# One more seven-product pair in the output projection, and forget-gate key sums broadcast through DRAM instead of PE transposes

A Trainium2 kernel in Tile, reviewed for correctness before it was run.

## The reference

~~~python
import jax, jax.numpy as jnp
from jax import lax
import numpy as np
D_MODEL = 2048
BATCH = 1
SEQ = 256
DEPTH = 1
HEAD_DIM = 128
N_FOX = 6
N_SB = 6
N_MEM = 4
N_MEM_TOK = 256
D_FF = 5632
CONV_W = 3
BLOCK_Q = 128
N_BRANCH = 3
EPS = 1e-6
FOX_W = N_FOX * HEAD_DIM
SB_W = N_SB * HEAD_DIM
MEM_W = N_MEM * HEAD_DIM
IN_COLS = 3 * FOX_W + N_FOX + 3 * SB_W + MEM_W + N_BRANCH * D_MODEL
kernel_name = 'fox_stickbreak_memory_gated_hybrid'
def rms_norm(t, g):
    tf = t.astype(jnp.float32)
    y = tf * lax.rsqrt(jnp.mean(tf * tf, axis=-1, keepdims=True) + EPS)
    return (y * g.astype(jnp.float32)).astype(t.dtype)
def split_heads(t, n):
    b, s, _ = t.shape
    return t.reshape(b, s, n, HEAD_DIM).transpose(0, 2, 1, 3)
def merge_heads(t):
    b, h, s, d = t.shape
    return t.transpose(0, 2, 1, 3).reshape(b, s, h * d)
def to_blocks(t):
    b, h, s = t.shape[:3]
    nb = s // BLOCK_Q
    t = t.reshape((b, h, nb, BLOCK_Q) + t.shape[3:])
    return jnp.moveaxis(t, 2, 0)
def from_blocks(t):
    nb, b, h, q, d = t.shape
    return jnp.moveaxis(t, 0, 2).reshape(b, h, nb * q, d)
def forgetting_attention(q, k, v, log_f):
    s_len = q.shape[2]
    scale = HEAD_DIM ** -0.5
    c = jnp.cumsum(log_f, axis=-1)
    key_pos = jnp.arange(s_len)
    def block(args):
        q_blk, c_blk, i = args
        q_pos = i * BLOCK_Q + jnp.arange(BLOCK_Q)
        s = jnp.einsum('bhqd,bhkd->bhqk', q_blk, k).astype(jnp.float32) * scale
        s = s + c_blk[..., :, None] - c[..., None, :]
        s = jnp.where(key_pos[None, :] <= q_pos[:, None], s, -jnp.inf)
        p = jax.nn.softmax(s, axis=-1)
        return jnp.einsum('bhqk,bhkd->bhqd', p.astype(v.dtype), v)
    nb = s_len // BLOCK_Q
    out = lax.map(block, (to_blocks(q), to_blocks(c), jnp.arange(nb)))
    return from_blocks(out)
def stick_breaking_attention(q, k, v):
    s_len = q.shape[2]
    scale = HEAD_DIM ** -0.5
    key_pos = jnp.arange(s_len)
    def block(args):
        q_blk, i = args
        q_pos = i * BLOCK_Q + jnp.arange(BLOCK_Q)
        z = jnp.einsum('bhqd,bhkd->bhqk', q_blk, k).astype(jnp.float32) * scale
        before = key_pos[None, :] < q_pos[:, None]
        log_beta = jax.nn.log_sigmoid(z)
        log_1m = jnp.where(before, log_beta - z, 0.0)
        log_remain = lax.cumsum(log_1m, axis=log_1m.ndim - 1, reverse=True) - log_1m
        a = jnp.where(before, jnp.exp(log_beta + log_remain), 0.0)
        return jnp.einsum('bhqk,bhkd->bhqd', a.astype(v.dtype), v)
    nb = s_len // BLOCK_Q
    out = lax.map(block, (to_blocks(q), jnp.arange(nb)))
    return from_blocks(out)
def memory_attention(q, k, v):
    s = jnp.einsum('bhqd,bhmd->bhqm', q, k).astype(jnp.float32) * (HEAD_DIM ** -0.5)
    p = jax.nn.softmax(s, axis=-1)
    return jnp.einsum('bhqm,bhmd->bhqd', p.astype(v.dtype), v)
def causal_depthwise_conv(u, w, b):
    c = u.shape[-1]
    y = lax.conv_general_dilated(u, w[:, None, :], window_strides=(1,),
                                 padding=[(CONV_W - 1, 0)],
                                 dimension_numbers=('NWC', 'WIO', 'NWC'),
                                 feature_group_count=c)
    return y + b
def setup_inputs(seed: int = 0) -> dict:
    key = jax.random.key(seed)
    ks = jax.random.split(key, 24)
    f32 = jnp.float32
    nrm = lambda k, shape, fan_in: jax.random.normal(k, shape, f32) * (fan_in ** -0.5)
    gain = lambda k, shape: 1.0 + 0.05 * jax.random.normal(k, shape, f32)
    x = jax.random.normal(ks[0], (BATCH, SEQ, D_MODEL), f32)
    mem = jax.random.normal(ks[1], (BATCH, N_MEM_TOK, D_MODEL), f32)
    b_forget = (jnp.linspace(1.0, 6.0, N_FOX, dtype=f32)[None, :]
                + 0.1 * jax.random.normal(ks[4], (DEPTH, N_FOX), f32))
    return {
        'x': x,
        'mem': mem,
        'g_mix': gain(ks[2], (DEPTH, D_MODEL)),
        'w_in': nrm(ks[3], (DEPTH, D_MODEL, IN_COLS), D_MODEL),
        'b_forget': b_forget,
        'g_q_fox': gain(ks[5], (DEPTH, HEAD_DIM)),
        'g_k_fox': gain(ks[6], (DEPTH, HEAD_DIM)),
        'g_mem': gain(ks[7], (DEPTH, D_MODEL)),
        'w_mem_kv': nrm(ks[8], (DEPTH, D_MODEL, 2 * MEM_W), D_MODEL),
        'g_q_mem': gain(ks[9], (DEPTH, HEAD_DIM)),
        'g_k_mem': gain(ks[10], (DEPTH, HEAD_DIM)),
        'w_br_fox': nrm(ks[11], (DEPTH, FOX_W, D_MODEL), FOX_W),
        'w_br_sb': nrm(ks[12], (DEPTH, SB_W, D_MODEL), SB_W),
        'w_br_mem': nrm(ks[13], (DEPTH, MEM_W, D_MODEL), MEM_W),
        'b_gate': 0.01 * jax.random.normal(ks[14], (DEPTH, N_BRANCH, D_MODEL), f32),
        'w_out': nrm(ks[15], (DEPTH, D_MODEL, D_MODEL), D_MODEL),
        'g_ffn': gain(ks[16], (DEPTH, D_MODEL)),
        'w_up': nrm(ks[17], (DEPTH, D_MODEL, 2 * D_FF), D_MODEL),
        'conv_w': nrm(ks[18], (DEPTH, CONV_W, 2 * D_FF), CONV_W),
        'conv_b': 0.01 * jax.random.normal(ks[19], (DEPTH, 2 * D_FF), f32),
        'w_down': nrm(ks[20], (DEPTH, D_FF, D_MODEL), D_FF),
    }
def reference(x, mem, g_mix, w_in, b_forget, g_q_fox, g_k_fox, g_mem, w_mem_kv,
              g_q_mem, g_k_mem, w_br_fox, w_br_sb, w_br_mem, b_gate, w_out,
              g_ffn, w_up, conv_w, conv_b, w_down):
    b, s, _ = x.shape
    cuts = np.cumsum([FOX_W, FOX_W, FOX_W, N_FOX, SB_W, SB_W, SB_W, MEM_W]).tolist()
    for l in range(DEPTH):
        h = rms_norm(x, g_mix[l])
        proj = h @ w_in[l]
        fq, fk, fv, f_logit, sq, sk, sv, mq, gates = jnp.split(proj, cuts, axis=-1)
        qa = rms_norm(split_heads(fq, N_FOX), g_q_fox[l])
        ka = rms_norm(split_heads(fk, N_FOX), g_k_fox[l])
        va = split_heads(fv, N_FOX)
        log_f = jax.nn.log_sigmoid(f_logit.astype(jnp.float32) + b_forget[l].astype(jnp.float32))
        o_fox = merge_heads(forgetting_attention(qa, ka, va, log_f.transpose(0, 2, 1)))
        o_sb = merge_heads(stick_breaking_attention(split_heads(sq, N_SB), split_heads(sk, N_SB),
                                                    split_heads(sv, N_SB)))
        mkv = rms_norm(mem, g_mem[l]) @ w_mem_kv[l]
        mk, mv = jnp.split(mkv, 2, axis=-1)
        qm = rms_norm(split_heads(mq, N_MEM), g_q_mem[l])
        km = rms_norm(split_heads(mk, N_MEM), g_k_mem[l])
        o_mem = merge_heads(memory_attention(qm, km, split_heads(mv, N_MEM)))
        g = jax.nn.sigmoid(gates.reshape(b, s, N_BRANCH, D_MODEL) + b_gate[l])
        merged = (g[:, :, 0] * (o_fox @ w_br_fox[l])
                  + g[:, :, 1] * (o_sb @ w_br_sb[l])
                  + g[:, :, 2] * (o_mem @ w_br_mem[l]))
        x = x + merged @ w_out[l]
        h2 = rms_norm(x, g_ffn[l])
        u = causal_depthwise_conv(h2 @ w_up[l], conv_w[l], conv_b[l])
        u_gate, u_val = jnp.split(u, 2, axis=-1)
        x = x + (jax.nn.silu(u_gate) * u_val) @ w_down[l]
    return x
_drawn_inputs = setup_inputs
def setup_inputs(seed=0):
    import zlib
    import numpy as np
    out = dict(_drawn_inputs(seed))
    spreads = {}
    factors = {'g_q_fox': 6.513,
     'g_k_fox': 7.273,
     'g_mem': 8.0,
     'g_q_mem': 8.0,
     'g_k_mem': 8.0,
     'b_gate': 8.0,
     'conv_b': 29.339,
     'g_ffn': 5.923}
    for name, (base, spread) in spreads.items():
        noise = np.random.default_rng([zlib.crc32(name.encode()), seed]).standard_normal(out[name].shape)
        drawn = base * np.exp(spread * noise) if base else spread * noise
        out[name] = __import__('jax').numpy.asarray(drawn.astype(out[name].dtype))
    for name, factor in factors.items():
        out[name] = (out[name] * factor).astype(out[name].dtype)
    return out
~~~

## The kernel before

This version passed the check below.

Parts that the change does not touch are left out, as marked.

~~~python
from collections import deque
from contextlib import ExitStack
import concourse.bass as bass
import concourse.tile as tile
from concourse import mybir
from concourse.masks import make_identity
from concourse._compat import with_exitstack
F32 = mybir.dt.float32
F32R = mybir.dt.float32r
AF = mybir.ActivationFunctionType
ALU = mybir.AluOpType
AX = mybir.AxisListType
P = 128
S = 256
NT = S // P
D = 2048
KT = D // P
HD = 128
N_FOX, N_SB, N_MEM = 6, 6, 4
FOX_W, SB_W, MEM_W = N_FOX * HD, N_SB * HD, N_MEM * HD
D_FF = 5632
FT = D_FF // P
EPS = 1e-6
SCALE = HD ** -0.5
NEG = -3.0e38
C_LOGIT = 3 * FOX_W
C_SB = C_LOGIT + N_FOX
C_MQ = C_SB + 3 * SB_W
C_GATE = C_MQ + MEM_W
PIECE = 1024
WBUFS = 4
SBUFS = 4
BLOCKS = 14
GS = 3
PF = 6
DU = 22
@with_exitstack
def hybrid_block(
    ctx: ExitStack,
    tc: tile.TileContext,
    x: bass.AP,
    mem: bass.AP,
    g_mix: bass.AP,
    w_in: bass.AP,
# ... lines 45 to 62 left out
):
    nc = tc.nc
    nc.scalar.preload_act_table_set("natural_log_exp_and_others")
    cst = ctx.enter_context(tc.tile_pool(name="cst", bufs=1))
    wp = ctx.enter_context(tc.tile_pool(name="wp", bufs=WBUFS))
    xt_pool = ctx.enter_context(tc.tile_pool(name="xt_pool", bufs=1))
    sm = ctx.enter_context(tc.tile_pool(name="sm", bufs=4))
    idle = cst.tile([P, 448], mybir.dt.bfloat16, name="idle")
    nc.vector.memset(idle, 0.0)
    sm_pad = sm.tile([P, 160], F32, tag="pad", bufs=1, name="sm_pad")
    nc.gpsimd.memset(sm_pad, 0.0)
    pp = ctx.enter_context(tc.tile_pool(name="pp", bufs=8, space=bass.MemoryType.PSUM))
    def bank(name):
        return pp.tile([P, 512], F32, tag="bank", name=name)
# ... lines 77 to 82 left out
    waiting, active, window = deque(), [], [2]
    def later(gen):
        waiting.append(gen)
    background = []
    def tick(beside=True):
        if beside:
            for g in background:
                next(g, None)
        while waiting and len(active) < window[0]:
            active.append([waiting.popleft(), 0])
        for a in list(active):
            if a[1] > 0:
# ... lines 95 to 100 left out
    issued = set()
    def until(*names):
        while not issued.issuperset(names):
            yield
# ... lines 105 to 111 left out
    def piece(src, a, n, name):
        raw = wp.tile([P, PIECE], F32, tag="raw", name=f"raw_{name}")
        hi = wp.tile([P, PIECE], F32R, tag="hi", bufs=SBUFS, name=f"hi_{name}")
        lo = wp.tile([P, PIECE], F32R, tag="lo", bufs=SBUFS, name=f"lo_{name}")
# ... lines 116 to 123 left out
    def passes(o, xk, t, wh, wl, first, last):
# ... lines 125 to 128 left out
        pin(nc.tensor.matmul(o, lhsT=xh, rhs=wl, start=False, stop=last))
    def product(x_of, w, nk, n0, n, name):
        ps = [bank(f"{name}_{t}") for t in range(NT)]
        wv = w.rearrange("(k p) n -> p k n", p=P)
        for k in range(0, nk, 2):
# ... lines 134 to 138 left out
            for j, t in order:
                xk = x_of(k + j)
                xs_ = xk[:, t * P : (t + 1) * P], xk[:, S + t * P : S + (t + 1) * P]
                three(ps[t][:, :n], *xs_, (wh[:, j], wl[:, j]), k + j == 0, k + j == nk - 1)
            tick()
        return ps
    def split_to(dst, src):
        nc.scalar.copy(dst[..., :S], src)
        nc.vector.tensor_tensor(dst[..., S:], src, dst[..., :S].bitcast(F32), ALU.subtract)
    def split_scaled(dsts, srcs, gs):
        for dst, src, g in zip(dsts, srcs, gs):
            pin(nc.scalar.activation(dst[:, :S], src, AF.Copy, scale=g))
        for dst, src, g in zip(dsts, srcs, gs):
            pin(
                nc.vector.scalar_tensor_tensor(
                    dst[:, S:], src, g, dst[:, :S].bitcast(F32), ALU.mult, ALU.subtract
                )
            )
    def transposed(dst, src, g, k, name, n=2):
        ps = bank(f"{name}_{k}")
        for j in range(n):
            for t in range(NT):
                pin(
                    nc.tensor.transpose(
                        ps[:, j * S + t * P : j * S + (t + 1) * P], src[:, t, (k + j) * P : (k + j + 1) * P], ident
                    )
                )
        js = range(n)
        split_scaled([dst(k + j) for j in js], [ps[:, j * S : (j + 1) * S] for j in js], [g(k + j) for j in js])
    def k_tiles(name):
        most = xt_pool.tile([P, KT - 2, 2 * S], F32R, tag="xt", name=name)
        rest = []
        def at(k):
            if k < KT - 2:
                return most[:, k]
            if not rest:
                rest.append(xt_pool.tile([P, 2, 2 * S], F32R, tag="xu", name=f"{name}_rest"))
            return rest[0][:, k - KT + 2]
        at.pair = lambda p: most[:, 2 * p : 2 * p + 2]
        return at
    o_plans = ("eessesse", "eessesse")
    g_plans = (("", "esesesee", "esesesee"), ("esesesee", "esesesee", "esesesee"))
    d_plans = (
        "efefefef" + "sef" * 4 + "ssefsfssfssee",
        "efefef" + "sss" + "esss" * 3 + "ssee",
    )
    T1, T3, T4, T2 = range(4)
    FS2, FS4, FS3, FS1 = range(4)
    in_order = tc.keep_in_program_order
    dram = ctx.enter_context(tc.tile_pool(name="dram", bufs=1, space=bass.MemoryType.DRAM))
    by_k = lambda w: w[0].rearrange("(k p) n -> p k n", p=P)
    sums_of = {}
    ordered = [False]
    halves = deque(
        (name, by_k(w), nb, pr, h)
        for name, w, plans in (("o", w_out, o_plans), ("d", w_down, d_plans))
        for nb, plan in enumerate(plans)
        for pr in range(plan.count("s"))
        for h in range(2)
    )
    def sums_in(w):
        both = w[:, 1:2].to_broadcast([P, 2, w.shape[2]])
        in_order(nc.vector.tensor_tensor(w[:, 0:2], w[:, 0:4:3], both, ALU.add))
        in_order(nc.vector.tensor_tensor(w[:, T2], w[:, T1], w[:, T2], ALU.add))
        in_order(nc.vector.tensor_tensor(w[:, T4], w[:, T2], w[:, T4], ALU.add))
    def kept_for(name, nb, pr):
        if (name, nb, pr) not in sums_of:
            at = f"kept_{name}{nb}_{pr}"
            sums_of[name, nb, pr] = dram.tile([P, 4, 512], F32, tag=at, name=at)
        return sums_of[name, nb, pr]
    def half_sums(staging, period, add, store, end):
        while halves and end not in issued:
            name, wv, nb, pr, h = halves.popleft()
            kept = kept_for(name, nb, pr)
            w = staging(f"pre_{name}{nb}_{pr}_{h}").rearrange("p (i c) -> p i c", i=4)
            n0 = nb * PIECE + h * 256
            for n in range(2):
                in_order(
                    nc.sync.dma_start(
                        w.rearrange("p (k n) c -> p k n c", k=2)[:, :, n],
                        wv[:, 2 * pr : 2 * pr + 2, n0 + n * 512 : n0 + n * 512 + 256],
                    )
                )
            for _ in range(add):
                yield
            sums_in(w)
            for _ in range(store - add):
                yield
            in_order(nc.sync.dma_start(kept[:, :, h * 256 : (h + 1) * 256], w))
            for _ in range(period - store):
                yield
    def pair_sums_ahead(staging, period, add, store, most=99, delay=0):
        due = deque()
        clock = 0
        for _ in range(delay):
            yield
        def step():
            while due and due[0][0] <= clock:
                _, kept, w = due.popleft()
                in_order(nc.sync.dma_start(kept, w))
        while len(halves) > 1 and halves[0][-1] == 0 and most:
            most -= 1
            name, wv, nb, pr, _ = halves.popleft()
            halves.popleft()
            kept = kept_for(name, nb, pr)
            w = staging(f"pre_{name}{nb}_{pr}")
            in_order(
                nc.sync.dma_start(
                    w.rearrange("p (k c) -> p k c", k=2), wv[:, 2 * pr : 2 * pr + 2, nb * PIECE : (nb + 1) * PIECE]
                )
            )
            w = w.rearrange("p (i c) -> p i c", i=4)
            due.append((clock + store, kept, w))
            for t in range(period):
                if t == add:
                    sums_in(w)
                step()
                clock += 1
                yield
        while due:
            step()
            clock += 1
            yield
    def parts(src, name):
        n = src.shape[1]
        hi = wp.tile([P, PIECE], F32R, tag="hi", bufs=SBUFS, name=f"hi_{name}")
        lo = wp.tile([P, PIECE], F32R, tag="lo", bufs=SBUFS, name=f"lo_{name}")
        nc.scalar.copy(hi[:, :n], src)
        nc.vector.tensor_tensor(lo[:, :n], src, hi[:, :n].bitcast(F32), ALU.subtract)
        return [(hi[:, i : i + 512], lo[:, i : i + 512]) for i in range(0, n, 512)]
    def three(o, ah, al, w, first=False, last=False):
        fix = in_order if ordered[0] else lambda ins: ins
        fix(nc.tensor.matmul(o, lhsT=ah, rhs=w[0], start=first, stop=False))
        fix(nc.tensor.matmul(o, lhsT=al, rhs=w[0], start=False, stop=False))
        fix(nc.tensor.matmul(o, lhsT=ah, rhs=w[1], start=False, stop=last))
    def pair_sums(pair, w, groups):
        v = pair.bitcast(F32).rearrange("p k (l c) -> p k l c", l=2)
        wa, wr = w if isinstance(w, tuple) else (w[:, :512], w[:, 512:])
        a, r = (half.rearrange("p (i q) -> p i q", i=4) for half in (wa, wr))
        nc.vector.tensor_tensor(wa.rearrange("p (k c) -> p k c", k=2), v[:, :, 0], v[:, :, 1], ALU.add)
        a10 = a[:, 1:2].to_broadcast([P, 2, P])
        nc.vector.tensor_tensor(r[:, FS3 : FS1 + 1], a[:, 0:4:3], a10, ALU.subtract)
        nc.vector.scalar_tensor_tensor(r[:, FS2], r[:, FS1], -1.0, a[:, 0], ALU.mult, ALU.subtract)
        nc.vector.tensor_tensor(r[:, FS4], r[:, FS2], a[:, 2], ALU.add)
        for dst, which in groups:
            nc.scalar.copy(dst[..., 0, :], r[:, which])
        for dst, which in groups:
            nc.vector.tensor_tensor(dst[..., 1, :], r[:, which], dst[..., 0, :].bitcast(F32), ALU.subtract)
    def gather(n0, Y, w):
        yield 1
        xr = lambda t, n: xres[:, t, n0 + n * 512 : n0 + (n + 1) * 512]
        w = w(f"e_{n0}")
        e, f = w[:, :512], w[:, 512:]
        nc.scalar.copy(e, Y[0])
        nc.vector.tensor_tensor(xr(0, 0), xr(0, 0), Y[0], ALU.add)
        nc.vector.tensor_tensor(e, e, Y[1], ALU.add)
        yield
        nc.vector.tensor_tensor(f, e, Y[2], ALU.add)
        nc.vector.tensor_tensor(xr(0, 1), xr(0, 1), f, ALU.subtract)
        yield
        nc.vector.tensor_tensor(f, e, Y[3], ALU.add)
# ... lines 300 to 303 left out
    def blocked(name, w, nb, n0, plan, pair, sums, raw_tile, t4_tile, gathered, ready=None, form=None, apart=None):
        wv = by_k(w)
        X = [[bank(f"x{name}{nb}_{t}_{n}") for n in range(2)] for t in range(NT)]
        Y = []
# ... lines 308 to 318 left out
        go_on = lambda: tick(beside=name != "g")
        def eight(p, first, last):
            by_bank = last and apart is not None
            w = []
# ... lines 323 to 373 left out
        def seven_here(p, first, last):
# ... lines 375 to 381 left out
            T1w, T3w = parts(t13, f"t_{name}{nb}_{2 * p}")
            three(Y[2], *f_of(p, FS1), T1w, first, last)
            three(Y[3], *f_of(p, FS3), T3w, first, last)
            T4w, T2w = parts(t42, f"t_{name}{nb}_{2 * p + 1}")
            three(X[1][0], *a_of(p, 1, 1), T4w)
            three(Y[1], *f_of(p, FS2), T2w, first, last)
            go_on()
        by_seven = seven_here if name == "g" else seven
        ahead = {}
        s, e = 0, ns
        for i, c in enumerate(plan):
            if c == "s":
                if s == 0:
                    if ready:
                        ready()
                    Y += [bank(f"y{name}{nb}_{j}") for j in range(4)]
                by_seven(s, s == 0, s == ns - 1)
                s += 1
                if s == ns:
                    later(gathered(n0, Y))
            elif c == "f":
                form()
            else:
                eight(e, i == 0, i == len(plan) - 1)
                e += 1
            if name == "g" and plan[i + 1 : i + 2] == "s":
                ahead[s] = prepared(s)
        finish()
        return X
    ident = cst.tile([P, P], F32, name="ident")
    make_identity(nc, ident)
    xres = cst.tile([P, NT, D], F32, tag="xres", name="xres")
    xv = x[0].rearrange("(t p) d -> p t d", p=P)
    mv = mem[0].rearrange("(t p) d -> p t d", p=P)
    memres = xt_pool.tile([P, NT, D], F32, tag="xt", name="memres")
    all_rows = cst.tile([2 * KT + 4, 2, P], F32, tag="rows", name="all_rows")
# ... lines 418 to 424 left out
    def to_columns(rows, dst, name):
        n = rows.shape[0]
        ps = bank(f"cols_{name}")
        nc.tensor.transpose(ps[:, :n], rows, ident[:n, :n])
        pin(nc.vector.tensor_copy(dst, ps[:, :n]))
    tiles_of = lambda g: g.rearrange("(k p) -> k p", p=P)
    def mem_piece(k, n=2):
        pin(nc.sync.dma_start(memres[:, :, k * P : (k + n) * P], mv[:, :, k * P : (k + n) * P]))
    rows_mem = load_rows(nc.scalar, [(tiles_of(g_mem[0]), KT)], "mem")
    mem_piece(0, 1)
    bfor = cst.tile([P, N_FOX], F32, name="bfor")
    ones_r = cst.tile([P, P], F32R, name="ones_r")
    ones = ones_r.bitcast(F32)
    nc.gpsimd.memset(ones, 1.0)
    upto = cst.tile([P, P], F32, name="upto")
    nc.gpsimd.affine_select(
        upto, ones, pattern=[[1, P]], compare_op=ALU.is_ge, fill=0.0, base=0, channel_multiplier=-1
    )
    after_r = cst.tile([P, P], F32R, name="after_r")
# ... lines 444 to 446 left out
    qscale = cst.tile([P, 1], F32, name="qscale")
    nc.vector.memset(qscale, SCALE)
    keep_busy(7)
    gmem_c = cst.tile([P, KT], F32, name="gmem_c")
    to_columns(rows_mem, gmem_c, "mem")
    gmix_c = cst.tile([P, 2 * KT + 4], F32, name="gmix_c")
# ... lines 453 to 455 left out
    gh = cst.tile([P, 4], F32, name="gh")
    taps = cst.tile([P, 4, 2 * FT], F32, tag="taps", name="taps")
# ... lines 458 to 480 left out
    def rsqrt_mean(dst, ss, n, count, name):
        a = sm.tile([P, 16], F32, tag="nwa", name=f"nwa_{name}")
        t = sm.tile([P, 16], F32, tag="nwt", name=f"nwt_{name}")
        y = sm.tile([P, 16], F32, tag="nwy", name=f"nwy_{name}")
# ... lines 485 to 491 left out
    def junk(name):
        return sm.tile([P, 512], F32, tag="junk", bufs=2, name=name)
# ... lines 494 to 501 left out
    def row_rstd(dst, ss, name):
        tot = sm.tile([P, NT], F32, tag="tot", name=f"tot_{name}")
        nc.vector.tensor_reduce(tot, ss, AX.X, ALU.add)
        rsqrt_mean(dst, tot, NT, D, name)
    scales = cst.tile([P, 4, NT], F32, name="scales")
    rstd, rneg, rstd_m, rstd_f = (scales[:, i] for i in range(4))
    ssm = cst.tile([P, NT, 4], F32, name="ssm")
    ssx = cst.tile([P, NT, 4], F32, name="ssx")
    ssf = cst.tile([P, NT, 4], F32, name="ssf")
    mix = ctx.enter_context(ExitStack())
    op = mix.enter_context(tc.tile_pool(name="op", bufs=1))
    bp = mix.enter_context(tc.tile_pool(name="bp", bufs=BLOCKS))
    gp = mix.enter_context(tc.tile_pool(name="gp", bufs=3))
    def block(name, dt=F32):
        return bp.tile([P, 1024], dt, tag="blk", name=name)
    def heads_of(b):
        return b.rearrange("p (h s) -> p h s", h=4)
    def rows_of(b):
        return b.rearrange("p (t n) -> p t n", t=NT)
    def plain_heads(ps, rs, name):
# ... lines 522 to 525 left out
    def norm_heads(ps, rs, name):
        y = plain_heads(ps, rs, name)
        ss = sm.tile([P, NT * 4], F32, tag="hss", name=f"hss_{name}")
# ... lines 529 to 534 left out
        r = sm.tile([P, NT * 4], F32, tag="hr", name=f"hr_{name}")
# ... lines 536 to 560 left out
    memT = op.tile([P, KT, 2 * S], F32R, tag="ot", name="memT")
# ... lines 562 to 589 left out
    def kv_tiles(k):
        return [
            wp.tile([P, PIECE], dt, tag=tag, bufs=n, name=f"{tag}_kv{k}")
# ... lines 593 to 602 left out
    for k in range(KT):
# ... lines 604 to 620 left out
        kv_part(k, 1, *w.pop(k)[1])
        for _ in range(0 if k < 3 else 1 if k < 8 else 3):
            if squares:
                j, t = squares.popleft()
                square_part(ssm, memres, j, "m", (t,))
        if k == 8:
# ... lines 627 to 631 left out
    finish()
    kmT = heads_of(block("kmT"))
    y = norm_heads(kv[0], rstd_m, "mk")
    vm = rows_of(block("vm"))
    for t in range(NT):
        nc.scalar.activation(vm[:, t], kv[1][t], AF.Copy, scale=rstd_m[:, t : t + 1])
    later(x_squares())
    later(heads_T(y, kmT, (gh[:, 3:4], gh[:, 3:4]), 2, "mk"))
    proj = lambda n0, n, name: product(xT, w_in[0], KT, n0, n, name)
    oT = op.tile([P, N_FOX + N_SB + N_MEM, 2 * S], F32R, tag="ot", name="oT")
    def softmax_rows(dst, src, name):
        nm = sm.tile([P, 1], F32, tag="nm", name=f"nm_{name}")
        nc.vector.tensor_reduce(nm, src, AX.X, ALU.max, negate=True)
        rs = sm.tile([P, 1], F32, tag="rs", name=f"rs_{name}")
        nc.scalar.activation(dst, src, AF.Exp, bias=nm, accum_out=rs)
        nc.vector.reciprocal(rs, rs)
        nc.vector.tensor_scalar(dst, dst, rs, None, ALU.mult)
    def weighted(pT, v, h, oh, o):
        c = slice((h % 4) * HD, (h % 4 + 1) * HD)
        vh = v[h // 4]
        nc.tensor.matmul(o[:, :S], lhsT=vh[:, 0, c], rhs=pT[:, :S], start=True, stop=False)
        nc.tensor.matmul(o[:, P:S], lhsT=vh[:, 1, c], rhs=pT[:, S : S + P], start=False, stop=True)
        split_to(oT[:, oh, :], o[:, :S])
    ps = proj(C_MQ, MEM_W, "mq")
    finish()
    staged = cst.tile([P, 2, 2 * PIECE], F32, tag="xres", name="staged")
    turn = [0]
    def in_turn(name):
        turn[0] += 1
        return staged[:, turn[0] % 2]
    background.append(pair_sums_ahead(in_turn, PF, 3, 7, most=13))
    qm = heads_of(block("qm"))
    y = norm_heads(ps, rstd, "mq")
    later(heads_T(y, qm, (gh[:, 2:3], gh[:, 2:3]), 2, "mq"))
    def mem_head(h):
        yield from until("mk", "mq")
        b = block(f"sm_{h}")
        s = b[:, : NT * S].rearrange("p (i s) -> p i s", i=NT)
        pT = b[:, NT * S :].rearrange("p (j s) -> p j s", j=NT)
        sp = bank(f"spm_{h}")
        for i in range(NT):
            nc.tensor.matmul(
                sp[:, i * S : (i + 1) * S], lhsT=qm[:, h, i * P : (i + 1) * P], rhs=kmT[:, h], start=True, stop=True
            )
        for i in range(NT):
            softmax_rows(s[:, i], sp[:, i * S : (i + 1) * S], f"m{h}_{i}")
        yield 3
        tp = bank(f"tpm_{h}")
        for i in range(NT):
            for j in range(NT):
                nc.tensor.transpose(tp[:, j * S + i * P : j * S + (i + 1) * P], s[:, i, j * P : (j + 1) * P], ident)
        nc.vector.tensor_copy(b[:, NT * S :], tp)
        yield
        for j in range(NT):
            nc.tensor.matmul(
                sp[:, :S], lhsT=vm[:, j, h * HD : (h + 1) * HD], rhs=pT[:, j], start=j == 0, stop=j == NT - 1
            )
        split_to(oT[:, N_FOX + N_SB + h, :], sp[:, :S])
    qk = [None] * 3
    vf = [None] * 2
    for c in range(3):
        ps = proj(c * 512, 512, f"f{c}")
        qk[c] = heads_of(block(f"qk_fox{c}"))
        y = norm_heads(ps, rstd, f"f{c}")
        gs = [gh[:, 0:1] if 4 * c + 2 * pr < N_FOX else gh[:, 1:2] for pr in range(2)]
        if c == 0:
            for h in range(N_MEM):
                later(mem_head(h))
        later(heads_T(y, qk[c], gs, 2, f"f{c}"))
    ps = proj(1536, 512, "f3")
    vf[0] = rows_of(block("vf0"))
    for t in range(NT):
        nc.scalar.activation(vf[0][:, t], ps[t], AF.Copy, scale=rstd[:, t : t + 1])
    ps = proj(2048, 262, "f4")
    vf[1] = rows_of(block("vf1"))
    logits = cst.tile([P, 4, NT * N_FOX], F32, name="logits").rearrange("p i (t h) -> p i t h", t=NT)
    fl, lf, ab, cq = (logits[:, i] for i in range(4))
    for t in range(NT):
        nc.scalar.activation(vf[1][:, t, :256], ps[t][:, :256], AF.Copy, scale=rstd[:, t : t + 1])
        nc.vector.scalar_tensor_tensor(
            fl[:, t], ps[t][:, 256:262], rstd[:, t : t + 1], bfor, ALU.mult, ALU.add
        )
    nc.scalar.activation(ab, fl, AF.Abs)
    nc.scalar.activation(ab, ab, AF.Exp, scale=-1.0)
    nc.scalar.activation(ab, ab, AF.Ln, bias=1.0)
    nc.vector.scalar_tensor_tensor(lf, fl, 0.0, ab, ALU.min, ALU.subtract)
    def running_sums():
        yield 2
        cps = bank("cps")
        nc.tensor.matmul(cps[:, :N_FOX], lhsT=upto, rhs=lf[:, 0], start=True, stop=True)
        nc.tensor.matmul(cps[:, 8 : 8 + N_FOX], lhsT=ones, rhs=lf[:, 0], start=True, stop=False)
        nc.tensor.matmul(cps[:, 8 : 8 + N_FOX], lhsT=upto, rhs=lf[:, 1], start=False, stop=True)
        nc.vector.tensor_copy(cq[:, 0], cps[:, :N_FOX])
        nc.vector.tensor_copy(cq[:, 1], cps[:, 8 : 8 + N_FOX])
        issued.add("sums")
    def fox_head(h):
        yield from until("sums", "f0", "f1", "f2")
        q, k = qk[h // 4][:, h % 4], qk[(N_FOX + h) // 4][:, (N_FOX + h) % 4]
        b = block(f"fx_{h}")
        cb = b[:, :S].rearrange("p (j s) -> p j s", j=NT)
        ck = b[:, S : 2 * S]
        s = (b[:, 2 * S : 2 * S + P], b[:, 2 * S + P : 3 * S + P])
        pT = b[:, : 3 * P]
        nc.vector.tensor_copy(cb, cq[:, :, h : h + 1].to_broadcast([P, NT, P]))
        yield
        A = bank(f"fa_{h}")
        B = bank(f"fb_{h}")
        for j in range(NT):
            nc.tensor.transpose(A[:, j * P : (j + 1) * P], cb[:, j], ident)
        nc.tensor.matmul(B[:, :P], lhsT=q[:, :P], rhs=k[:, :P], start=True, stop=True)
        nc.tensor.matmul(A[:, S:], lhsT=q[:, P:], rhs=k, start=True, stop=True)
        nc.scalar.copy(ck, A[:, :S])
        for i, sp in enumerate((B[:, :P], A[:, S:])):
            nk = (i + 1) * P
            nc.vector.scalar_tensor_tensor(s[i], sp, cq[:, i, h : h + 1], ck[:, :nk], ALU.add, ALU.subtract)
            nc.gpsimd.affine_select(
                s[i][:, nk - P :], s[i][:, nk - P :], pattern=[[-1, P]], compare_op=ALU.is_ge,
                fill=NEG, base=0, channel_multiplier=1,
            )
            softmax_rows(s[i], s[i], f"f{h}_{i}")
        yield 3
        tp = B[:, P:]
        nc.tensor.transpose(tp[:, :P], s[0], ident)
        nc.tensor.transpose(tp[:, P : 2 * P], s[1][:, :P], ident)
        nc.tensor.transpose(tp[:, 2 * P :], s[1][:, P:], ident)
        nc.vector.tensor_copy(pT, tp)
        yield
        weighted(pT, vf, h, h, A)
    later(running_sums())
    for h in range(N_FOX):
        later(fox_head(h))
    qs = [None] * 3
    vs = [None] * 2
    for c in range(3):
        ps = proj(C_SB + c * 512, 512, f"s{c}")
        qs[c] = heads_of(block(f"qk_sb{c}"))
        y = plain_heads(ps, rstd, f"s{c}")
        gs = [qscale if 4 * c + 2 * pr < N_SB else None for pr in range(2)]
        later(heads_T(y, qs[c], gs, 0, f"s{c}"))
    W3 = 3 * P
    def diagonal(a):
        for c in (0, S):
            nc.gpsimd.affine_select(
                a[:, c : c + P], a[:, c : c + P], pattern=[[1, P]], compare_op=ALU.is_gt,
                fill=0.0, base=0, channel_multiplier=-1,
            )
    def sb_head(h):
        yield from until("s0", "s1", "s2")
        q, k = qs[h // 4][:, h % 4], qs[(N_SB + h) // 4][:, (N_SB + h) % 4]
        b = block(f"sb_{h}")
        lb, l1 = b[:, :W3], b[:, W3 : 2 * W3]
        Z = bank(f"z_{h}")
# ... lines 784 to 786 left out
        nc.scalar.activation(lb, z, AF.Abs)
        nc.scalar.activation(lb, lb, AF.Exp, scale=-1.0)
        nc.scalar.activation(lb, lb, AF.Ln, bias=1.0)
        nc.vector.scalar_tensor_tensor(lb, z, 0.0, lb, ALU.min, ALU.subtract)
        nc.vector.tensor_tensor(l1, lb, z, ALU.subtract)
        diagonal(l1)
        yield 2
        parts_of = block(f"ls_{h}", F32R).rearrange("p (i c) -> p i c", i=2)
        ls = [parts_of[:, i, :W3] for i in range(2)]
        nc.scalar.copy(ls[0], l1)
        nc.vector.tensor_tensor(ls[1], l1, ls[0].bitcast(F32), ALU.subtract)
        yield 1
# ... lines 799 to 817 left out
    ps = proj(C_SB + 2048, 256, "s4")
    vs[1] = rows_of(block("vs1"))
    for t in range(NT):
        nc.scalar.activation(vs[1][:, t, :256], ps[t][:, :256], AF.Copy, scale=rstd[:, t : t + 1])
    issued.add("vs1")
    for g in background:
        deque(g, 0)
    background.clear()
    xs = cst.tile([P, GS, 4, 2, P], F32R, tag="xres", name="xs")
    def x_sums():
        for _ in range(4):
            yield
        for p in range(GS):
            pair_sums(xT.pair(p), (junk(f"xa_{p}"), junk(f"xr_{p}")), [(xs[:, p], slice(0, 4))])
            for _ in range(3):
                yield
    background.append(x_sums())
    background.append(
        half_sums(lambda name: gp.tile([P, 1024], F32, tag="pre", bufs=1, name=name), 8, 2, 5, "merged")
    )
    mT = [None] * (KT // 2)
    branches = ((w_br_fox, 0, N_FOX, 0), (w_br_mem, N_FOX + N_SB, N_MEM, 2), (w_br_sb, N_FOX, N_SB, 1))
    def merged_T(acc, n):
        yield 1
        for pr in range(2):
            m = block(f"mT_{n}_{pr}", F32R).rearrange("p (j s) -> p j s", j=2)
            tp = bank(f"mt_{n}_{pr}")
            for j in range(2):
                for t in range(NT):
                    c = (2 * pr + j) * P
                    nc.tensor.transpose(tp[:, j * S + t * P : j * S + (t + 1) * P], acc[:, t, c : c + P], ident)
            split_to(m, tp.rearrange("p (j s) -> p j s", j=2))
            mT[2 * n + pr] = m
            yield
    ms = {}
    def merged_sums():
        yield 1
        for p in range(o_plans[0].count("s")):
            ms[p] = block(f"ms_{p}", F32R).rearrange("p (f l q) -> p f l q", f=4, l=2)
            pair_sums(mT[p], block(f"mw_{p}"), [(ms[p], slice(0, 4))])
            yield 3
    raw_g = lambda name: wp.tile([P, PIECE], F32, tag="raw", name=name)
    def sigmoids(tiles):
        for v in tiles:
            in_order(nc.scalar.activation(v, v, AF.Sigmoid))
            yield
    ordered[0] = True
    for m in range(2):
        gate = []
        for b, plan in enumerate(g_plans[m]):
            g, bias = [], []
            def biases(m=m, b=b, bias=bias):
                for n in (2 * m, 2 * m + 1):
                    bias.append(gp.tile([P, 512], F32, tag="bg", name=f"bg_{n}_{b}"))
                    nc.sync.dma_start(bias[-1], b_gate[0, b, n * 512 : (n + 1) * 512].partition_broadcast(P))
            def gathered(n0, Y, m=m, b=b, g=g, bias=bias):
                w = block(f"gw_{m}_{b}")
                g += [rows_of(block(f"g_{m}_{b}_{n}")) for n in range(2)]
                e, f = w[:, :512], w[:, 512:]
                scaled = lambda dst, src, c, n: nc.vector.scalar_tensor_tensor(
                    dst, src, c, bias[n], ALU.mult, ALU.add
                )
                nc.scalar.copy(e, Y[0])
                scaled(g[0][:, 0], Y[0], rstd[:, 0:1], 0)
                nc.vector.tensor_tensor(e, e, Y[1], ALU.add)
                yield
                nc.vector.tensor_tensor(f, e, Y[2], ALU.add)
                scaled(g[1][:, 0], f, rneg[:, 0:1], 1)
                nc.vector.tensor_tensor(f, e, Y[3], ALU.add)
                scaled(g[0][:, 1], f, rstd[:, 1:2], 0)
                yield
                nc.vector.tensor_tensor(f, f, Y[2], ALU.add)
                scaled(g[1][:, 1], f, rneg[:, 1:2], 1)
            def ready():
                finish()
                if "heads" not in issued:
                    issued.add("heads")
                    window[0] = 2
                    later(sigmoids(gate[0] + gate[1]))
# ... lines 897 to 909 left out
            X = blocked(
# ... lines 911 to 918 left out
        for n in range(2):
            acc = gate[branches[0][3]][n]
            for i, (w, k0, nk, b) in enumerate(branches):
                ps = product(lambda k: oT[:, k0 + k], w[0], nk, (2 * m + n) * 512, 512, f"b{2 * m + n}_{b}")
                if (m, n, i) == (1, 0, 1):
                    xres = cst.tile([P, NT, D], F32, tag="xres", name="xres_again")
                    for t in range(NT):
                        nc.sync.dma_start(xres[:, t], xv[:, t])
                for t in range(NT):
                    g = gate[b][n]
                    if i == 0:
                        nc.vector.tensor_tensor(acc[:, t], g[:, t], ps[t], ALU.mult)
                    else:
                        nc.vector.tensor_tensor(g[:, t], g[:, t], ps[t], ALU.mult)
                        nc.vector.tensor_tensor(acc[:, t], acc[:, t], g[:, t], ALU.add)
            later(merged_T(acc, 2 * m + n))
    ordered[0] = False
    hT = k_tiles("hT")
    rbc = cst.tile([P, S], F32, tag="rbc", name="rbc")
    def hidden_T(n):
# ... lines 939 to 943 left out
        if n == 3:
            row_rstd(rstd_f, ssf, "f")
            row = dram.tile([NT, P], F32, tag="rstd_row", name="rstd_row")
            nc.gpsimd.dma_start(row.rearrange("t p -> p t"), rstd_f)
            nc.gpsimd.dma_start(rbc, row.rearrange("t p -> (t p)").partition_broadcast(P))
    issued.add("merged")
    loads = [0]
    def raw_tile(name, own):
        loads[0] += 1
        at = loads[0] % (WBUFS + 2) if loads[0] > 10 else 0
        if at < WBUFS:
            return wp.tile([P, PIECE], F32, tag="raw", name=name)
        if at == WBUFS:
            return own(name)
        return xt_pool.tile([P, PIECE], F32, tag="xu", name=name)
    raw_o = lambda name: raw_tile(name, lambda name: gp.tile([P, PIECE], F32, tag="pre", bufs=1, name=name))
    t4_o = (junk, lambda name: block(name)[:, :512])
    for nb, plan in enumerate(o_plans):
        X = blocked(
            "o", w_out, nb, nb * PIECE, plan, lambda p, j: mT[p][:, j], lambda p, f: ms[p][:, f], raw_o, t4_o[nb],
            lambda n0, Y: gather(n0, Y, block),
        )
        for n in range(2):
            for t in range(NT):
                o = xres[:, t, nb * PIECE + n * 512 : nb * PIECE + (n + 1) * 512]
                nc.vector.tensor_tensor(o, o, X[t][n], ALU.add)
            later(hidden_T(2 * nb + n))
    assert all(next(g, None) is None for g in background)
    background.clear()
    mix.close()
    ff = ctx.enter_context(tc.tile_pool(name="ff", bufs=1))
    FA = FT - 4
    aT = ff.tile([P, FA, 2 * S], F32R, bufs=1, name="aT")
    ends = []
    ends_tile = lambda name, dt: ff.tile([P, 2, PIECE], dt, tag="ends", bufs=1, name=name)
    background.append(
        pair_sums_ahead(lambda name: ends_tile(name, F32).rearrange("p i c -> p (i c)"), 8, 1, 5, delay=DU)
    )
    def a_pair(p):
        if p < FA // 2:
            return aT[:, 2 * p : 2 * p + 2]
        if not ends:
            ends.append(ends_tile("a_ends", F32R).rearrange("p i (k c) -> p i k c", k=2))
        return ends[0][:, p - FA // 2]
    uv = ctx.enter_context(ExitStack())
    cp = uv.enter_context(tc.tile_pool(name="cp", bufs=2))
    upv = w_up[0].rearrange("(k p) n -> p k n", p=P)
    pads = []
    def padded():
        for i in range(2):
            u = cp.tile([P, S + 2], F32, bufs=1, name=f"u_{i}")
            nc.vector.memset(u[:, 0:2], 0.0)
            pads.append(u)
    ys = {}
    def out_of(ps, dst):
# ... lines 999 to 1001 left out
    def y_tile(f, s):
        return cp.tile([P, S], F32, tag="y", bufs=6, name=f"y_{f}_{s}")
# ... lines 1004 to 1021 left out
    def conv(ps, f, s):
        taken(out_of(ps, cp.tile([P, S], F32, tag="cr", bufs=2, name=f"cr_{f}_{s}")), None, f, s)
# ... lines 1024 to 1067 left out
    def place(shape, dt, tag, name):
        if not dn:
            uv.close()
            dn.append(ctx.enter_context(tc.tile_pool(name="dn", bufs=1)))
        return dn[0].tile(shape, dt, tag=tag, name=name)
    ov = out[0].rearrange("(t p) d -> p t d", p=P)
    N0, N1 = (plan.count("s") for plan in d_plans)
    sf = xt_pool.tile([P, 28, 2, P], F32R, tag="xt", name="sf")
# ... lines 1076 to 1090 left out
    def form():
        p = formed[0]
        formed[0] += 1
        if p == 9:
            sf_rest.extend(cst.tile([P, 2, P], F32R, tag=tag, name=f"sf_{tag}") for tag in ("rbc", "taps", "rows"))
# ... lines 1096 to 1105 left out
    for nb, plan in enumerate(d_plans):
        apart = [] if nb == 1 else None
        X = blocked(
# ... lines 1109 to 1123 left out
_INS = [
# ... lines 1125 to 1127 left out
_OUTS = [((1, 256, 2048), 'float32')]
def kernel(**inputs):
# ... lines 1130 to 1136 left out
    for name in _INS:
        a = _np.ascontiguousarray(inputs[name])
        arrays[f"in_{name}_dram"] = a
        args.append(nc.dram_tensor(f"in_{name}_dram", a.shape, _mybir.dt.from_np(a.dtype), kind="ExternalInput").ap())
    for i, (shape, dtype) in enumerate(_OUTS):
        dt = _mybir.dt.from_np(_np.dtype(dtype))
        args.append(nc.dram_tensor(f"out_{i}_dram", shape, dt, kind="ExternalOutput").ap())
# ... lines 1144 to 1149 left out
~~~

## The change

The output projection moves a fifth row pair (pair 6) of each column block from eight products to the seven-product scheme. Its weight sums are prepared earlier by a new generator `first_sums` and by a denser `pair_sums_ahead` period. The activation sums for pair 6 are kept in the slot that `oT` leaves free. The fox heads no longer build their key-side cumulative sums with transposes and a PSUM copy: `running_sums` writes them to DRAM once and reads them back broadcast over all partitions. The `f4` projection moves ahead of `f3` so that this round trip overlaps with compute.

~~~diff
--- before.py
+++ after.py
@@ -1,6 +1,7 @@
 from collections import deque
 from contextlib import ExitStack
+from itertools import cycle
 import concourse.bass as bass
 import concourse.tile as tile
 from concourse import mybir
 from concourse.masks import make_identity
@@ -31,9 +32,9 @@
 WBUFS = 4
 SBUFS = 4
 BLOCKS = 14
 GS = 3
-PF = 6
+PF = (6, 5)
 DU = 22
 @with_exitstack
 def hybrid_block(
     ctx: ExitStack,
@@ -175,9 +176,9 @@
                 rest.append(xt_pool.tile([P, 2, 2 * S], F32R, tag="xu", name=f"{name}_rest"))
             return rest[0][:, k - KT + 2]
         at.pair = lambda p: most[:, 2 * p : 2 * p + 2]
         return at
-    o_plans = ("eessesse", "eessesse")
+    o_plans = ("eessssse", "eessssse")
     g_plans = (("", "esesesee", "esesesee"), ("esesesee", "esesesee", "esesesee"))
     d_plans = (
         "efefefef" + "sef" * 4 + "ssefsfssfssee",
         "efefef" + "sss" + "esss" * 3 + "ssee",
@@ -186,15 +187,17 @@
     FS2, FS4, FS3, FS1 = range(4)
     in_order = tc.keep_in_program_order
     dram = ctx.enter_context(tc.tile_pool(name="dram", bufs=1, space=bass.MemoryType.DRAM))
     by_k = lambda w: w[0].rearrange("(k p) n -> p k n", p=P)
+    o_sevens = (0, 1, 2, 3, 6)
+    pairs = lambda name, n: o_sevens if name == "o" else range(n)
     sums_of = {}
     ordered = [False]
     halves = deque(
         (name, by_k(w), nb, pr, h)
         for name, w, plans in (("o", w_out, o_plans), ("d", w_down, d_plans))
         for nb, plan in enumerate(plans)
-        for pr in range(plan.count("s"))
+        for pr in pairs(name, plan.count("s"))
         for h in range(2)
     )
     def sums_in(w):
         both = w[:, 1:2].to_broadcast([P, 2, w.shape[2]])
@@ -235,8 +238,9 @@
         def step():
             while due and due[0][0] <= clock:
                 _, kept, w = due.popleft()
                 in_order(nc.sync.dma_start(kept, w))
+        periods = cycle(period if isinstance(period, tuple) else (period,))
         while len(halves) > 1 and halves[0][-1] == 0 and most:
             most -= 1
             name, wv, nb, pr, _ = halves.popleft()
             halves.popleft()
@@ -248,17 +252,43 @@
                 )
             )
             w = w.rearrange("p (i c) -> p i c", i=4)
             due.append((clock + store, kept, w))
-            for t in range(period):
+            for t in range(next(periods)):
                 if t == add:
                     sums_in(w)
                 step()
                 clock += 1
                 yield
         while due:
             step()
             clock += 1
+            yield
+    def first_sums():
+        name, wv, nb, pr, _ = halves.popleft()
+        halves.popleft()
+        kept = kept_for(name, nb, pr)
+        two = []
+        for h in range(2):
+            w = block(f"pre_{name}{nb}_{pr}_{h}").rearrange("p (i c) -> p i c", i=4)
+            two.append(w)
+            n0 = nb * PIECE + h * 256
+            for n in range(2):
+                in_order(
+                    nc.sync.dma_start(
+                        w.rearrange("p (k n) c -> p k n c", k=2)[:, :, n],
+                        wv[:, 2 * pr : 2 * pr + 2, n0 + n * 512 : n0 + n * 512 + 256],
+                    )
+                )
+            yield
+            yield
+        for w in two:
+            sums_in(w)
+            yield
+        for _ in range(3):
+            yield
+        for h, w in enumerate(two):
+            in_order(nc.sync.dma_start(kept[:, :, h * 256 : (h + 1) * 256], w))
             yield
     def parts(src, name):
         n = src.shape[1]
         hi = wp.tile([P, PIECE], F32R, tag="hi", bufs=SBUFS, name=f"hi_{name}")
@@ -387,23 +417,25 @@
             three(Y[1], *f_of(p, FS2), T2w, first, last)
             go_on()
         by_seven = seven_here if name == "g" else seven
         ahead = {}
-        s, e = 0, ns
+        s, e = 0, 0
+        sp = pairs(name, ns)
+        ep = [p for p in range(len(plan) - plan.count("f")) if p not in sp]
         for i, c in enumerate(plan):
             if c == "s":
                 if s == 0:
                     if ready:
                         ready()
                     Y += [bank(f"y{name}{nb}_{j}") for j in range(4)]
-                by_seven(s, s == 0, s == ns - 1)
+                by_seven(sp[s], s == 0, s == ns - 1)
                 s += 1
                 if s == ns:
                     later(gathered(n0, Y))
             elif c == "f":
                 form()
             else:
-                eight(e, i == 0, i == len(plan) - 1)
+                eight(ep[e], i == 0, i == len(plan) - 1)
                 e += 1
             if name == "g" and plan[i + 1 : i + 2] == "s":
                 ahead[s] = prepared(s)
         finish()
@@ -651,16 +683,17 @@
         vh = v[h // 4]
         nc.tensor.matmul(o[:, :S], lhsT=vh[:, 0, c], rhs=pT[:, :S], start=True, stop=False)
         nc.tensor.matmul(o[:, P:S], lhsT=vh[:, 1, c], rhs=pT[:, S : S + P], start=False, stop=True)
         split_to(oT[:, oh, :], o[:, :S])
+    background.append(first_sums())
     ps = proj(C_MQ, MEM_W, "mq")
     finish()
     staged = cst.tile([P, 2, 2 * PIECE], F32, tag="xres", name="staged")
     turn = [0]
     def in_turn(name):
         turn[0] += 1
         return staged[:, turn[0] % 2]
-    background.append(pair_sums_ahead(in_turn, PF, 3, 7, most=13))
+    background.append(pair_sums_ahead(in_turn, PF, 3, 7, most=14))
     qm = heads_of(block("qm"))
     y = norm_heads(ps, rstd, "mq")
     later(heads_T(y, qm, (gh[:, 2:3], gh[:, 2:3]), 2, "mq"))
     def mem_head(h):
@@ -697,12 +730,8 @@
         if c == 0:
             for h in range(N_MEM):
                 later(mem_head(h))
         later(heads_T(y, qk[c], gs, 2, f"f{c}"))
-    ps = proj(1536, 512, "f3")
-    vf[0] = rows_of(block("vf0"))
-    for t in range(NT):
-        nc.scalar.activation(vf[0][:, t], ps[t], AF.Copy, scale=rstd[:, t : t + 1])
     ps = proj(2048, 262, "f4")
     vf[1] = rows_of(block("vf1"))
     logits = cst.tile([P, 4, NT * N_FOX], F32, name="logits").rearrange("p i (t h) -> p i t h", t=NT)
     fl, lf, ab, cq = (logits[:, i] for i in range(4))
@@ -714,37 +743,45 @@
     nc.scalar.activation(ab, fl, AF.Abs)
     nc.scalar.activation(ab, ab, AF.Exp, scale=-1.0)
     nc.scalar.activation(ab, ab, AF.Ln, bias=1.0)
     nc.vector.scalar_tensor_tensor(lf, fl, 0.0, ab, ALU.min, ALU.subtract)
+    ck = [None] * N_FOX
     def running_sums():
         yield 2
         cps = bank("cps")
         nc.tensor.matmul(cps[:, :N_FOX], lhsT=upto, rhs=lf[:, 0], start=True, stop=True)
         nc.tensor.matmul(cps[:, 8 : 8 + N_FOX], lhsT=ones, rhs=lf[:, 0], start=True, stop=False)
         nc.tensor.matmul(cps[:, 8 : 8 + N_FOX], lhsT=upto, rhs=lf[:, 1], start=False, stop=True)
         nc.vector.tensor_copy(cq[:, 0], cps[:, :N_FOX])
         nc.vector.tensor_copy(cq[:, 1], cps[:, 8 : 8 + N_FOX])
+        for h0, n, tag, bufs in ((0, 4, "pre", 1), (4, 2, "bg", 3)):
+            row = dram.tile([S, n], F32, tag=f"ck_row{n}", name=f"ck_row{n}")
+            nc.gpsimd.dma_start(row.rearrange("(t p) h -> p t h", t=NT), cq[:, :, h0 : h0 + n])
+            every = gp.tile([P, S * n], F32, tag=tag, bufs=bufs, name=f"ck{n}")
+            nc.gpsimd.dma_start(every, row.rearrange("s h -> (s h)").partition_broadcast(P))
+            for h in range(n):
+                ck[h0 + h] = every.rearrange("p (s h) -> p h s", h=n)[:, h]
+        yield 5
         issued.add("sums")
+    later(running_sums())
+    ps = proj(1536, 512, "f3")
+    vf[0] = rows_of(block("vf0"))
+    for t in range(NT):
+        nc.scalar.activation(vf[0][:, t], ps[t], AF.Copy, scale=rstd[:, t : t + 1])
+    issued.add("vf0")
     def fox_head(h):
         yield from until("sums", "f0", "f1", "f2")
         q, k = qk[h // 4][:, h % 4], qk[(N_FOX + h) // 4][:, (N_FOX + h) % 4]
         b = block(f"fx_{h}")
-        cb = b[:, :S].rearrange("p (j s) -> p j s", j=NT)
-        ck = b[:, S : 2 * S]
         s = (b[:, 2 * S : 2 * S + P], b[:, 2 * S + P : 3 * S + P])
         pT = b[:, : 3 * P]
-        nc.vector.tensor_copy(cb, cq[:, :, h : h + 1].to_broadcast([P, NT, P]))
-        yield
         A = bank(f"fa_{h}")
         B = bank(f"fb_{h}")
-        for j in range(NT):
-            nc.tensor.transpose(A[:, j * P : (j + 1) * P], cb[:, j], ident)
         nc.tensor.matmul(B[:, :P], lhsT=q[:, :P], rhs=k[:, :P], start=True, stop=True)
         nc.tensor.matmul(A[:, S:], lhsT=q[:, P:], rhs=k, start=True, stop=True)
-        nc.scalar.copy(ck, A[:, :S])
         for i, sp in enumerate((B[:, :P], A[:, S:])):
             nk = (i + 1) * P
-            nc.vector.scalar_tensor_tensor(s[i], sp, cq[:, i, h : h + 1], ck[:, :nk], ALU.add, ALU.subtract)
+            nc.vector.scalar_tensor_tensor(s[i], sp, cq[:, i, h : h + 1], ck[h][:, :nk], ALU.add, ALU.subtract)
             nc.gpsimd.affine_select(
                 s[i][:, nk - P :], s[i][:, nk - P :], pattern=[[-1, P]], compare_op=ALU.is_ge,
                 fill=NEG, base=0, channel_multiplier=1,
             )
@@ -755,10 +792,10 @@
         nc.tensor.transpose(tp[:, P : 2 * P], s[1][:, :P], ident)
         nc.tensor.transpose(tp[:, 2 * P :], s[1][:, P:], ident)
         nc.vector.tensor_copy(pT, tp)
         yield
+        yield from until("vf0")
         weighted(pT, vf, h, h, A)
-    later(running_sums())
     for h in range(N_FOX):
         later(fox_head(h))
     qs = [None] * 3
     vs = [None] * 2
@@ -851,12 +888,17 @@
             yield
     ms = {}
     def merged_sums():
         yield 1
-        for p in range(o_plans[0].count("s")):
+        for p in range(4):
             ms[p] = block(f"ms_{p}", F32R).rearrange("p (f l q) -> p f l q", f=4, l=2)
             pair_sums(mT[p], block(f"mw_{p}"), [(ms[p], slice(0, 4))])
             yield 3
+    def last_merged_sums():
+        yield 2
+        after = op.tile([P, KT, 2 * S], F32R, tag="ot", name="m_after")
+        ms[6] = after[:, 0:2].rearrange("p k c -> p (k c)").rearrange("p (f l q) -> p f l q", f=4, l=2)
+        pair_sums(mT[6], block("mw_6"), [(ms[6], slice(0, 4))])
     raw_g = lambda name: wp.tile([P, PIECE], F32, tag="raw", name=name)
     def sigmoids(tiles):
         for v in tiles:
             in_order(nc.scalar.activation(v, v, AF.Sigmoid))
@@ -957,8 +999,9 @@
             return own(name)
         return xt_pool.tile([P, PIECE], F32, tag="xu", name=name)
     raw_o = lambda name: raw_tile(name, lambda name: gp.tile([P, PIECE], F32, tag="pre", bufs=1, name=name))
     t4_o = (junk, lambda name: block(name)[:, :512])
+    later(last_merged_sums())
     for nb, plan in enumerate(o_plans):
         X = blocked(
             "o", w_out, nb, nb * PIECE, plan, lambda p, j: mT[p][:, j], lambda p, f: ms[p][:, f], raw_o, t4_o[nb],
             lambda n0, Y: gather(n0, Y, block),
~~~

## The check

The check is the build for the chip, then a run in the instruction-level simulator with its race detector on. The run must end, and the outputs must be finite and agree with the reference within bounds. The ways it can end:

A. it passes
B. a data race: two accesses to the same memory (SBUF, PSUM or DRAM) that nothing orders, a PSUM bank conflict among them
C. a semaphore race: a wait that different increments can meet, or an increment or clear that is not ordered with a wait and can change what the wait sees
D. deadlock or hang: instructions wait on each other for ever, whether the build finds the cycle, the simulator stops, or the run times out
E. NaN or inf turns up in an output or on the way
F. wrong values: finite, but they differ from the reference by more than the check allows
G. a read of memory that was never written or still holds another tile's data, or an access out of bounds
H. the build refuses the kernel: no space, an operand or instruction that the hardware rules do not allow, or a check of the builder such as low-precision accumulation
I. the chip stops the program with an error

## The review, before the run

**Pair indexing.** `o_sevens = (0, 1, 2, 3, 6)` leaves `ep = [4, 5, 7]`, and the plan "eessssse" has five s and three e. All eight pairs are covered once. For d and g, `sp` is `range(ns)` and `ep` starts at `ns`, as before. `halves` uses the same `pairs`, so `kept_o*_6` exists. `mT[6]` comes from `merged_T(acc, 3)` with pr=0, which is k-tiles 12 and 13. Those are the rows that `2 * pr : 2 * pr + 2` takes from `w_out`.

**Work queue counts.** `first_sums` takes one pair and `most=14` takes fourteen: ten o and five d. Before it was eight and five, so `half_sums` starts at the same place. With periods 6 and 5, the same half of `staged` is loaded again 11 clocks later, after its store at clock 7.

**`first_sums`.** The shapes copy `half_sums`: [P,4,256] blocks, two loads each, both halves of `kept` stored. Its first `next` falls in the `mq` projection, before `pair_sums_ahead` is appended, so the pops are in order. It holds two blocks until about the third tick of `f0`. Only about five to seven of the 14 blocks are live then.

**`ms[6]` against its use.** This is a trace-order matter: `ms[6]` must exist when the seven at plan index 6 is traced. `merged_T(acc, 3)` is ahead in the FIFO and yields 1 before writing `mT[6]`; `last_merged_sums` yields 2. Even if `merged_sums` still holds a window place, the sums appear around tick 6 or 7. With two ticks per pair, twelve ticks precede index 6. The old layout suggests that rate: `merged_T` needs banks within the opening "ee", before X and Y take all eight. The tick calls themselves are mostly not shown.

**`m_after` in tag "ot".** `oT`'s last readers are the branch products, traced earlier. The view 2×512 = 4·2·128 fits, and `pair_sums` writes both parts of all four sums, so nothing unwritten is read.

**Block slots.** When `mw_6` is first written, the live tiles are eight `mT`, four `ms` and `mw_6`: 13 of 14. If `mT[7]` is not yet out, `acc` takes its place and the count is the same. `e_0` comes after `mw_6` is done. In the second block, 12 plus one T4 block and `e_1` is 14, as before.

**`ck` tiles.** `row[t*P+p, h] = cq[p,t,h]`, broadcast as `(s h)` and viewed `p h s`, equals the old transposed copy exactly. Both DMAs go through a DRAM tile that Tile tracks, the pattern `rstd_row` already uses. The read-back therefore waits on the write's completion, and the heads wait on the read-back.

**Shared slots "pre" (1) and "bg" (3).** The hazard would be `half_sums` or `biases` allocating before the fox heads' reads are traced. A fox head takes six ticks at window 2, so six heads take about 18 ticks. They start at the beginning of `s0`, and `s0` to `s4` give 40 ticks. Both tiles are read out before `half_sums` is appended and the gates begin.

**Fox PSUM.** `A[:, :S]` is first written by `weighted`, whose first matmul has `start=True`. `B` is used as before. Live banks are at most four for two heads plus the projection's two. `until("vf0")` is met at once, because the heads are queued after `issued.add("vf0")`.

**`f4` before `f3`.** `logits` depends only on `f4`. `cps` takes one bank while `f3` holds two. No read moves ahead of its producer.

**Numerics.** One more of eight pairs goes through the seven-product scheme with the same hi/lo splits, so error growth is slight. The `ck` change is exact.

The least trust belongs to slot pressure around `last_merged_sums` and the faster fox/sb head cadence, since `sb_head`'s bank use is partly hidden. The counts that can be made all fit.

A 82%, B 2%, C 1%, D 6%, E 1%, F 3%, G 1%, H 4%, I 0%.

Forecast: A

## The result

The version passed the check. It also gave the right result on a Trainium2 chip.

## Why

No earlier try is shown and no run with a part left out, so the pass and the right result on the chip are the only measurements. What follows is read from the code.

**Key sums through DRAM.** `cq` is filled by two `tensor_copy` calls. It is then written with `nc.gpsimd.dma_start(row.rearrange("(t p) h -> p t h", t=NT), ...)` and read back into `every`. `row` is a tile of the `dram` pool and both transfers are traced in that order, so the dependency between them is tracked. `rstd_row` already worked this way.

The index works out: row `t*128+p`, column `h` holds `cq[p,t,h0+h]`, and the view `"p (s h) -> p h s"` takes column `h` back out for all 256 keys. A slip such as `h=N_FOX` in that view would not divide 1024 or 512 evenly. A view `"p (h s)"` would build and give wrong values (not run).

**Shared slots.** `ck4` takes the only "pre" slot and `ck2` one of three "bg" slots. The sizes match: 256·4 = 1024 and 256·2 = 512. The next users are `half_sums`, appended after `s4`, and the `biases` of the gate loop. Six fox heads at two in the window need about 18 ticks, while the projections `s0` to `s4` give about 40. Had `half_sums` been appended next to `fox_head`, a later tile of "pre" could have needed the slot before the last `ck` read was traced (not run).

**Fox PSUM and block.** With the transposes gone, `A[:, :S]` is first written by `weighted`, whose first matmul has `start=True` over all of `o[:, :S]`. The second accumulates into `P:S`, which the first has just written. `A[:, S:]` was read before that. In the block, `pT` covers columns 0–383 and `s` covers 512–895, so the columns that `cb` and `ck` used to fill are not read unwritten.

**Waits in the generators.** `running_sums` is queued before every `fox_head`, so a head in `until("sums", ...)` cannot keep it out of the window. `issued.add("vf0")` stands before the heads are queued.

**Staging halves.** A half of `staged` loaded at clock c is stored at c+7 and loaded again at c+11, since the periods are 6 and 5. If two periods summed to 7 or less, the reload would be traced before the store and `kept` would receive another pair's data (not run).

**Pair 6.** `sp` is (0, 1, 2, 3, 6) and `ep` is [4, 5, 7], so each pair is used once. `halves` uses the same `pairs`, so the kept sums have matching keys. Had `by_seven(s, ...)` stayed, the fifth seven would have asked for the kept sums of pair 4, which do not exist.

`ms[6]` needs `mT[6]`. `merged_T(acc, 3)` is ahead in the queue and waits 1 tick, while `last_merged_sums` waits 2. `m_after` takes the "ot" slot after every branch product that reads `oT` has been traced. `pair_sums` fills all four sums, high and low parts.

**What stays open.** The bodies of `finish` and `seven`, and parts of `tick`, `eight` and `sb_head`, are left out. The tick counts, the block count of 13 of 14 and the bank count are therefore estimates, and for the second column block the review counts 14 of 14. The pass shows that the slots and the trace order suffice, not by how much. The size of the error added by the fifth seven-product pair is not shown either, only that it stays within the bounds.

## On a chip

The race detector covers DRAM and reported nothing between the write of `row` and its broadcast read, but a simulator run does not by itself show that the read sees the landed write on hardware. The Trainium skill, "DMA: Bandwidth & Descriptors", says that one engine or queue does not order two DMAs and that the order has to come from a wait on the first one's completion semaphore. Here the version also gave the right result on a chip, which supports the order for that run; speed and margin are not shown.

## The review in hindsight

The forecast of A was right. The deciding steps were the ones that put numbers on trace order. "`merged_T(acc, 3)` is ahead in the FIFO and yields 1 before writing `mT[6]`; `last_merged_sums` yields 2" closed the way `mT[6]` could be missing when its sums are traced. Tick 6 or 7 against the twelve ticks before index 6 answered whether `ms[6]` is there in time, as far as the inferred tick rate holds. That "six heads take about 18 ticks", against 40, answered the reuse of the "pre" and "bg" slots in the same way.

The index check of `row` against the old transposed copy closed wrong values from the new path. The staging check, reload at 11 against store at 7, closed the tighter period.

One small gap: the review does not note that columns 384–511 of the fox block are now never written. The slices `pT = b[:, : 3 * P]` and `s` starting at `2 * S` show that nothing reads them. The two-ticks-per-pair rate was an inference, and the review said so.

## What to carry to other kernels

When code is traced by interleaved generators, list for each new tile the tick at which its producer runs, its last read, and the next tile of the same tag, and compare them with numbers. When a staging buffer's period is shortened, check that the store is still traced before the reload of the same half. When a contiguous index range becomes a list, check that every user of the index agrees with that one list: queue, kept sums, activation sums and the remaining items. For data sent through DRAM and read back, make sure the read waits on the write's completion, since a shared queue does not order the two.
